# A change to a kernel

A Trainium2 kernel in raw Bass. Each change is traced through the code before it is run; then its result is given, and at the end why.

## The inputs

From the reference program:

~~~python
D_MODEL = 1024
BATCH = 1
SEQ = 512
DEPTH = 2
N_META = 16
CHUNK = 64
EPS = 1e-6
HG_HEADS = 4
HG_DIM = 128
HG_WIDTH = HG_HEADS * HG_DIM
RET_HEADS = 4
RET_DK = 32
RET_DV = 64
RET_QK_WIDTH = RET_HEADS * RET_DK
RET_V_WIDTH = RET_HEADS * RET_DV
ROPE_BASE = 10000.0
LRU_WIDTH = 256
LRU_BLOCKS = 4
LRU_BLOCK = LRU_WIDTH // LRU_BLOCKS
LRU_CONV = 4
LRU_C = 8.0
D_MIX = HG_WIDTH + RET_V_WIDTH + LRU_WIDTH
IN_SIZES = (HG_WIDTH, HG_WIDTH, HG_WIDTH, HG_WIDTH,
            RET_QK_WIDTH, RET_QK_WIDTH, RET_V_WIDTH, RET_V_WIDTH,
            LRU_WIDTH, LRU_WIDTH)
IN_COLS = sum(IN_SIZES)
IN_SPLITS = tuple(int(s) for s in np.cumsum(IN_SIZES)[:-1])
D_FF = 2816
FFN_CONV = 3
N_MIXERS = 2
N_ATTN_LAYERS = (DEPTH + 1) // 2
N_GMLP_LAYERS = DEPTH // 2
DIFF_HEADS = 8
DIFF_HEAD_DIM = D_MODEL // DIFF_HEADS // 2
DIFF_V_DIM = 2 * DIFF_HEAD_DIM
DIFF_QK_WIDTH = DIFF_HEADS * 2 * DIFF_HEAD_DIM
DIFF_V_WIDTH = DIFF_HEADS * DIFF_V_DIM
Q_BLOCK = 128
GMLP_GROUPS = 8
def setup_inputs(seed=0):
    out = dict(first_inputs(seed))
    for name, value in second_inputs(seed + 1).items():
        if name != "x":
            out[name + "_2"] = value
    return out
def setup_inputs(seed=0):
    import zlib
    import numpy as np
    out = dict(_drawn_inputs(seed))
    spreads = {}
    factors = {'lru_gate_a_b': 6.231, 'lru_gate_i_b': 4.59}
    for name, (base, spread) in spreads.items():
        noise = np.random.default_rng([zlib.crc32(name.encode()), seed]).standard_normal(out[name].shape)
        drawn = base * np.exp(spread * noise) if base else spread * noise
        out[name] = __import__('jax').numpy.asarray(drawn.astype(out[name].dtype))
    for name, factor in factors.items():
        out[name] = (out[name] * factor).astype(out[name].dtype)
    return out
~~~

## The kernel

This version passes the check below. Parts that the changes do not touch are left out, as marked.

~~~python
from contextlib import ExitStack
import numpy as np
import concourse.bass as bass
from concourse import mybir
F32 = mybir.dt.float32
F32R = mybir.dt.float32r
ALU = mybir.AluOpType
ACT = mybir.ActivationFunctionType
AX = mybir.AxisListType
ds = bass.ds
P = 128
D = 1024
KD = D // P
META, SEQ = 16, 512
T1 = META + SEQ
# ... lines 16 to 26 left out
HH, RH, RDK, RDV = 4, 4, 32, 64
AH, AD = 8, 64
LAM_INIT = 0.8 - 0.6
# ... lines 30 to 32 left out
MIX_TILES = 26
# ... lines 34 to 37 left out
TILE_RQ, TILE_RK, TILE_RV, TILE_LX, TILE_HF, TILE_HQ, TILE_HI, TILE_RG, TILE_LY, TILE_HG = \
    0, 1, 2, 4, 6, 10, 14, 18, 20, 22
TAPS = 4
# ... lines 41 to 60 left out
COL = {key: n for n, key in enumerate(ROWS)}
NROW_TILES = -(-len(ROWS) // P)
# ... lines 63 to 100 left out
    lg = np.log1p(-np.exp2(-5.0 - np.arange(RH)))
    tabs = []
    for sign, scale in ((1, 1.0), (-1, RDK ** -0.5)):
# ... lines 104 to 133 left out
    at, done = {}, 0
    for h, c in counts.items():
        at[h] = steps[done:done + c]
# ... lines 137 to 143 left out
SMALL_AT = (3, 16, 38)
# ... lines 145 to 148 left out
class Signal:
    def __init__(self, sem, events):
        self.sem = sem
        self.place = {e: n + 1 for n, e in enumerate(events)}
    def at(self, *event):
        return self.place[event]
# ... lines 155 to 160 left out
def build(nc, a, out, upto=99):
    ctx = ExitStack()
    with ctx:
        def sb(name, cols, dt=F32):
            return ctx.enter_context(nc.sbuf_tensor(name, [P, cols], dt))
        def sem(name):
            return ctx.enter_context(nc.semaphore(name))
        h = sb("h", KD * T1)
        xhigh = sb("xhigh", KD * T1, F32R)
        xlow = sb("xlow", KD * T1, F32R)
# ... lines 171 to 174 left out
        fresh = sb("fresh", 2 * T1)
        sqr = sb("sqr", 2 * T1)
        acc = sb("acc", T1)
        rstd = sb("rstd", T1)
        par = sb("par", NROW_TILES * P)
# ... lines 180 to 211 left out
        lamv = rg.sb("lamv", 4 * AD)
        rg = Region("mix")
        XP = T1 + TAPS - 1
        hg_gate = rg.sb("hg_gate", HH * T1)
# ... lines 216 to 219 left out
        ret_gate = rg.sb("ret_gate", 2 * T1)
        lru_gate_at = rg.at
        lru_gate = rg.sb("lru_gate", 2 * T1)
        logf_at = rg.at
        logf = rg.sb("logf", HH * T1)
        kk = rg.sb("kk", HH * T1)
        ro = rg.sb("ro", 2 * T1)
        lh = rg.sb("lh", 2 * T1)
        lr = rg.sb("lr", 2 * T1)
# ... lines 229 to 242 left out
        rv = rg.sb("rv", 2 * T1)
        lx = rg.sb("lx", 2 * XP)
        assert rg.at <= ret_gate_at
        rg = Region("mixr", ret_gate_at)
        rq = rg.sb("rq", T1)
        rk = rg.sb("rk", T1)
# ... lines 249 to 251 left out
        cv = rg.sb("cv", 2 * T1)
# ... lines 253 to 259 left out
        assert rg.at <= lev_at + (2 * 7 * 256 + 512) * 4
# ... lines 261 to 267 stand in the diff
        hidh = rg.sb("hidh", HF * T1, F32R)
# ... lines 269 to 281 left out
        at = rg.sb("at", 2 * T2)
# ... lines 283 to 298 left out
        GA = 11
# ... lines 300 to 313 left out
        big = ctx.enter_context(nc.psum_tensor("big", [P, 2048], F32))
        misc = ctx.enter_context(nc.psum_tensor("misc", [P, 2048], F32))
        BANK = 512
# ... lines 317 to 342 left out
        plan = []
# ... lines 344 to 372 left out
        plan = plan[:upto]
        used = [x for ph in plan for x in ph[2:] for x in (x if isinstance(x, list) else [x])]
        for ph in plan:
# ... lines 376 to 382 left out
        norm_of, tile_of, fill_of, unfresh, gain_of, x_of = {}, {}, {}, {}, {}, {}
        norms, tiles, fills, norm_T, wide_of = 0, 0, 0, [], {}
        for n, ph in enumerate(plan):
            T = T1 if n < 3 else TE if n == 3 else T2
            norm_of[n], tile_of[n] = norms, tiles
            fill_of[n] = fills
            if ph[0] == "final":
                continue
            wide_of[norms] = norms - sum(p[0] == "attn" for p in plan[:n])
# ... lines 392 to 402 stand in the diff
                gain_of[n], x_of[n] = ("mix_norm_2", 1), (xhigh, xlow)
            if ph[0] == "mix":
                tiles += MIX_TILES + 2 * KD
                fills += 4
            elif ph[0] == "attn":
# ... lines 408 to 415 left out
        for n, ph in enumerate(plan):
# ... lines 417 to 419 left out
        par_in, tab_in, gatew_in, lam_in, ws_in = [sem(n) for n in ("par_in", "tab_in", "gatew_in", "lam_in", "ws_in")]
        gate_zero, squares_in, par_in_soft = sem("gate_zero"), sem("squares_in"), sem("par_in_soft")
        x_turned, par_turned = sem("x_turned"), sem("par_turned")
        par_ready, small_step = sem("par_ready"), sem("small_step")
        small_act = sem("small_act")
# ... lines 425 to 428 left out
        slab_done, first_half = sem("slab_done"), sem("first_half")
        tile_out = [sem(f"tile_out{n}") for n in range(2)]
# ... lines 431 to 433 left out
        fresh_ready, xhigh_ready, x_ready = sem("fresh_ready"), sem("xhigh_ready"), sem("x_ready")
# ... lines 435 to 440 left out
        L2 = range(2)
        CH = range(len(CHUNKS))
        UN = range(len(UNITS))
        seq = [list(range(2, 2 + len(LEVELS[c > 0]))) + [0, 1] for c, _ in UNITS]
# ... lines 445 to 450 stand in the diff
        every_unit = [(l, u) for l in L2 for u in UN]
        inner_unit = [x for x in every_unit if UNITS[x[1]][0] < len(CHUNKS) - 1]
        every_chunk = [(l, c) for l in L2 for c in CH]
# ... lines 454 to 494 left out
        rgated = Signal(sem("rgated"), pairs)
        lgated = Signal(sem("lgated"), pairs)
        pad_zero = Signal(sem("pad_zero"), [(l,) for l in L2])
        cv_start = Signal(sem("cv_start"), pairs)
# ... lines 499 to 502 left out
        lru_step = Signal(sem("lru_step"), [(l, p, n) for l in L2 for part in (0, 1) for p in range(2)
                                            for n in (range(4) if part == 0 else range(4, 6))])
# ... lines 505 to 519 left out
        def hc(k, T=T1):
            return h[:, ds(k * T1 + (T1 - T), T)]
        def c1(t, k, n=T1, off=0):
            return t[:, ds(k * T1 + off, n)]
        def c2(t, k, n=T2, off=0):
            return t[:, ds(k * T2 + off, n)]
        def pcol(name, l, k=0):
            c = COL[(name, l, k)]
            return par[:, c:c + 1]
        def pdyn(name, l, k):
            return par[:, ds(COL[(name, l, 0)] + k, 1)]
        def wide(ps, slot, T):
            at0 = slot * 1024 + (BANK - parts(T)[0][1] if T > T2 else 0)
            return ps[:, at0:at0 + T]
# ... lines 534 to 538 left out
        S_LB, S_OML, S_OMLS, S_SP, S_NSP, S_GQ, S_SUB, S_NLAM, S_TMP, S_FG = 0, 8, 16, 24, 28, 32, 33, 34, 36, 56
        def sm(c, n=1):
            return small[:, c:c + n]
        def gain(n, k):
            if plan[n - 1][0] == "final":
                return small[:, ds(S_FG + k, 1)]
            return pdyn(*gain_of[n], k)
# ... lines 546 to 635 left out
        def _(eng):
# ... lines 637 to 643 left out
            def high_of(n):
                if n < n_slabs:
                    st = [s for s in stages if s.base <= n < s.base + s.slabs][0]
                    high_part(st, (n - st.base) % 2, (n - st.base) // 2)
# ... lines 648 to 658 left out
            def squares_of(j, k, s, T):
                eng.activation(c1(sqr, s, T), hc(k, T), ACT.Square).then_inc(squared, 1)
            def split_fresh(n, q, dst):
                eng.wait_ge(fresh_ready, q + 1 - unfresh[n])
                n = dst.shape[-1]
                eng.copy(dst, c1(fresh, q % 2, n)).then_inc(xhigh_ready, 1)
            SMALL_EXPS = ((S_TMP, S_TMP, 8), (S_TMP + 8, S_TMP + 8, 4), (S_TMP + 12, S_TMP + 12, 2))
            for k in range(KD):
                eng.wait_ge(h_loaded, k + 1)
# ... lines 668 to 674 stand in the diff
                    return
                T = norm_T[norm_of[m]]
                final = plan[m - 1][0] == "final"
                eng.wait_ge(tile_out[s], tiles_done)
                squares_free(norm_of[m], k)
# ... lines 680 to 702 left out
            def ffn(n, ph):
                T, drop = norm_T[norm_of[n]], norm_T[norm_of[n]] - kept(n)
                j0 = FFN_AT[n]
                for half in range(2):
# ... lines 707 to 709 left out
                    def body(i, ahead):
# ... lines 711 to 713 left out
                        if ph[0] == "cffn":
# ... lines 715 to 724 left out
                            eng.activation(zu[:, drop:T], wide(big, 1, T)[:, drop:T], ACT.Identity,
                                           bias=pdyn("ffn_conv_b", l, NF + f),
                                           scale=pdyn("ffn_conv_w", l, 2 * 2 * NF + NF + f)).then_inc(z_ready, 1)
# ... lines 728 to 745 left out
# ... lines 746 to 773 stand in the diff
                    b = bcum[:, 256 * (u % 2):256 * (u % 2) + nh * w]
                    g0 = steps.index((l, u, 2))
                    if part == 0:
# ... lines 777 to 782 left out
                    for p in range(0, CUT) if part == 0 else range(CUT, len(seq[u])):
# ... lines 784 to 791 left out
                        if j == 1:
                            for n in range(nh):
                                ins = eng.activation(e[:, n * w:(n + 1) * w], b[:, n * w:(n + 1) * w], ACT.Exp,
# ... lines 795 to 841 left out
                def out_high(c):
# ... lines 843 to 845 left out
                    eng.copy(by_chunk(oph, c), src).then_inc(oph_ready.sem, 1)
                def gate_sigmoid(p):
                    for x, (name, dst) in enumerate((("lru_gate_a_b", lr), ("lru_gate_i_b", li))):
                        eng.wait_ge(gated.sem, gated.at(l, p, "ai"[x]))
                        eng.activation(c1(dst, p), wide(misc, x, T1), ACT.Sigmoid, bias=pcol(name, l, p)
                                       ).then_inc(gsig.sem, 1)
                def ret_copy(c):
                    tk, w = CHUNKS[c]
                    at0 = 2 * BANK
# ... lines 855 to 896 stand in the diff
                for i in range(HH):
# ... lines 898 to 913 stand in the diff
                    eng.wait_ge(rgated.sem if j < 2 else lgated.sem, rgated.at(l, j) if j < 2 else lgated.at(l, j - 2))
                    eng.copy(c1(xhigh, 4 + j), c1(ro, j) if j < 2 else c1(lh, j - 2)).then_inc(xhigh_ready, 1)
# ... lines 916 to 931 stand in the diff
# ... lines 932 to 959 left out
            def attn(n, ph):
                first, outa, outb = ph[2], ph[3], ph[4]
                s0, t0, q0 = first.base, tile_of[n], fill_of[n]
                OB, VX = big[:, BANK:2 * BANK], big[:, 3 * BANK:4 * BANK]
                def leave(j):
                    x, m = ATT_TILES[j]
                    src = wide(big, j % 2, T2)
                    eng.wait_ge(slab_done, s0 + j + 1)
                    if x == 2:
                        if m >= 2:
                            eng.wait_ge(vturned, m - 1)
                        eng.copy(c2(vt, m % 2), src).then_inc(tile_out[j % 2], 1)
                        return
                    back = 2 if x else 3
                    if m >= back:
                        eng.wait_ge(ascored, 3 * (m - back + 1))
                    eng.copy(c2(kt, m % 2) if x else c2(qt, m % 3), src)
                    if m:
                        eng.wait_ge(qkms_done, m)
                    eng.activation(c1(sqr, x, T2), src, ACT.Square).then_inc(tile_out[j % 2], 1)
                def exps(i):
# ... lines 981 to 985 left out
                    for y, b in enumerate(bs):
                        L = (b + 1) * P
# ... lines 988 to 1114 left out
            for n, ph in enumerate(plan):
                if ph[0] == "mix":
                    mix(n, ph)
# ... lines 1118 to 1126 stand in the diff
            step = [0]
            def link(ins):
# ... lines 1129 to 1190 stand in the diff
                    eng.wait_ge(root_step, roots[0] * ROOT_STEPS)
                eng.memset(acc[:, 0:T], 0.0).then_inc(summed, 1)
            def add_squares(j, k, s, T):
                eng.wait_ge(squared, 8 * j + k + 1)
                eng.wait_ge(summed, 9 * j + 1 + k)
                eng.tensor_tensor(acc[:, 0:T], acc[:, 0:T], c1(sqr, s, T), ALU.add).then_inc(summed, 1)
            roots = [0]
            def root(dst, src, eps, done, tmp=acc, ahead=None):
# ... lines 1199 to 1201 left out
                def step(m, ins):
# ... lines 1203 to 1216 left out
            def give(q, write):
                if q >= 2:
                    eng.wait_ge(x_ready, q - 1)
                write(q % 2).then_inc(fresh_ready, 1)
            def split_low(q, high, low):
                eng.wait_ge(xhigh_ready, q + 1)
                n = high.shape[-1]
                eng.tensor_tensor(low, c1(fresh, q % 2, n), high.bitcast(F32), ALU.subtract).then_inc(x_ready, 1)
            def norm_root(j, T):
                eng.wait_ge(ms_done, j + 1)
                root(rcol[:, 0:len(blocks(T))], misc[:, 0:len(blocks(T))], EPS, rstd_ready, rcol2)
                eng.wait_ge(rstd_spread, wide_of[j] + 1)
                eng.tensor_copy(rstd[:, 0:T], by_block(misc, 0, T)).then_inc(rstd_wide, 1)
                eng.wait_ge(rstd_wide, wide_of[j] + 1)
            def low_of(n, k, T):
                xh, xl = x_of[n]
                eng.wait_ge(xhigh_ready, fill_of[n] + k + 1)
                eng.scalar_tensor_tensor(out=c1(xl, k, T), in0=hc(k, T), scalar=gain(n, k),
                                         in1=c1(xh, k, T).bitcast(F32), op0=ALU.mult, op1=ALU.subtract
                                         ).then_inc(x_ready, 1)
            def final_root(j):
                step = [0]
# ... lines 1239 to 1249 left out
                eng.tensor_tensor(rcol[:, 8:12], rcol[:, 0:4], rcol[:, 4:8], ALU.mult).then_inc(rstd_ready, 1)
# ... lines 1251 to 1267 stand in the diff
                eng.tensor_copy(hc(k), misc[:, (k % 2) * 1024 + 496:(k % 2) * 1024 + 1024]).then_inc(h_loaded, 1)
            for k in range(KD):
                add_squares(0, k, k % 2, T1)
            eng.wait_ge(par_turned, NROW_TILES)
# ... lines 1272 to 1277 stand in the diff
                halves_done(st, s, i)
                eng.tensor_tensor(hc(2 * i + s, T), wide(big, s, T), hc(2 * i + s, T), ALU.add
                                  ).then_inc(tile_out[s], 1)
# ... lines 1281 to 1325 left out
            def ffn(n, ph):
# ... lines 1327 to 1329 left out
                for half in range(2):
# ... lines 1331 to 1372 left out
                            eng.scalar_tensor_tensor(out=hc(k, T2), in0=hc(k, T2), scalar=pcol("final_norm_g", None, k),
                                                     in1=by_block(misc, 0, T2), op0=ALU.mult, op1=ALU.mult
                                                     ).then_inc(final_done, 1)
                        eng.wait_ge(final_done, KD)
                    repeat(eng, 1, HF, body)
                    residual(down, n, tile0 + 2 * HF, K, scale=None if conv else 0.5, last=half == 1)
            def mix(n, ph):
                l, first, outa, outb = ph[1], ph[2], ph[3], ph[4]
# ... lines 1381 to 1388 stand in the diff
                    b = bcum[:, 256 * (u % 2):256 * (u % 2) + len(heads) * w]
                    if u >= 2:
                        eng.wait_ge(exp_ready.sem, exp_ready.at(l, u - 2, 1))
                    for n, i in enumerate(heads):
                        ins = eng.tensor_tensor_scan(b[:, n * w:(n + 1) * w], one[:, 0:w],
                                                     logf[:, i * T1 + tk:i * T1 + tk + w], 0.0, ALU.mult, ALU.add)
                    ins.then_inc(scanned.sem, 1)
# ... lines 1396 to 1499 left out
                def rope(x):
# ... lines 1501 to 1508 left out
                    eng.tensor_tensor(t[:, :], t[:, :], rtmp[:, 0:T1], ALU.add).then_inc(rope_step.sem, 1)
                def conv(p):
                    eng.wait_ge(cv_start.sem, cv_start.at(l, p))
                    for m in range(TAPS - 1):
                        if m:
                            eng.wait_ge(cv_step.sem, cv_step.at(l, p, m - 1))
                        eng.scalar_tensor_tensor(out=c1(cv, p), in0=lx[:, p * XP + m:p * XP + m + T1],
# ... lines 1516 to 1522 stand in the diff
                def recurrence(p, part):
                    A, TH, I = c1(la, p), c1(lr, p), c1(li, p)
                    def chain(m, ins):
                        ins.then_inc(lru_step.sem, 1)
                        eng.wait_ge(lru_step.sem, lru_step.at(l, p, m))
# ... lines 1528 to 1557 left out
                def ret_carry(c):
# ... lines 1559 to 1561 left out
                        eng.tensor_copy(rstate[:, :], u).then_inc(rstate_ready.sem, 1)
# ... lines 1563 to 1609 stand in the diff
                    eng.tensor_tensor(c1(xlow, 4 + j), c1(ro, j) if j < 2 else c1(lh, j - 2),
                                      c1(xhigh, 4 + j).bitcast(F32), ALU.subtract).then_inc(x_ready, 1)
                for u in range(LAST):
                    select(u)
                    prep(u + 1, 1)
                    if u + 2 <= LAST:
# ... lines 1616 to 1621 stand in the diff
                        eng.wait_ge(gates_ready.sem, gates_ready.at(l, "ret"))
                        for p in range(2):
                            eng.wait_ge(rnormed.sem, rnormed.at(l, p))
                            eng.tensor_tensor(c1(ro, p), c1(ro, p), c1(ret_gate, p), ALU.mult).then_inc(rgated.sem, 1)
                        eng.wait_ge(gates_ready.sem, gates_ready.at(l, "lru"))
                        for p in range(2):
                            eng.tensor_tensor(c1(lh, p), c1(lh, p), c1(lru_gate, p), ALU.mult).then_inc(lgated.sem, 1)
# ... lines 1629 to 1648 left out
            def attn(n, ph):
                first, outa, outb = ph[2], ph[3], ph[4]
                s0, t0, q0 = first.base, tile_of[n], fill_of[n]
                SX, VX = 3 * BANK, big[:, 3 * BANK:4 * BANK]
# ... lines 1653 to 1762 left out
            def gmlp(n, ph):
# ... lines 1764 to 1852 left out
                for m in range(NG - 5, NG):
                    gate(m)
# ... lines 1855 to 1861 stand in the diff
                    continue
                if ph[0] in ("cffn", "ffn"):
                    if plan[n - 1][0] != "final":
                        norm_root(norm_of[n], norm_T[norm_of[n]])
                elif ph[0] == "attn":
                    pass
# ... lines 1868 to 1876 stand in the diff
            ident = square("identity")
            def slab(s, kc, xh, xl, T, slot, x0=0, width=T1, start=True, stop=True, before=None):
# ... lines 1879 to 1900 left out
            def first_pair(st, tile0, T, q0, width=T1, X=None, n=None, spread=True):
                xh, xl = X or (xhigh, xlow)
                for step in range(KD + LAG):
                    if step in (0, LAG):
                        slab_ready(st.base + step // LAG)
                        slot_free(step // LAG, tile0 // 2)
                    if n is not None and step == MEANS_AT:
                        norm_means(n)
                    if n is not None and spread and step == SPREAD_AT:
                        norm_spread(n)
                    if step < KD:
                        eng.wait_ge(x_ready, q0 + step + 1)
                    for s, k in ((0, step), (1, step - LAG)):
                        if not 0 <= k < KD:
                            continue
                        for y, (w, x) in enumerate(((whigh, xh), (whigh, xl), (wlow, xh))):
                            for c, cn in parts(T):
                                mm = eng.matmul(wide(big, s, T)[:, c:c + cn],
                                                w[:, (s * KC + k) * P:(s * KC + k + 1) * P],
                                                x[:, k * width + c:k * width + c + cn],
                                                start=k == 0 and y == 0, stop=k == KD - 1 and y == 2)
                        if k == KD - 1:
                            mm.then_inc(slab_done, 1)
# ... lines 1924 to 1940 left out
            def norm_means(n):
                j = norm_of[n]
                T = norm_T[j]
                eng.wait_ge(summed, 9 * (j + 1))
                mm = column_means(misc, 0, "mean1024", acc, T)
                if plan[n - 1][0] == "final":
                    eng.wait_ge(summed2, 9)
                    mm = column_means(misc, 4, "mean1024", acc2, T)
                mm.then_inc(ms_done, 1)
            def norm_spread(n):
                j = norm_of[n]
                T = norm_T[j]
                eng.wait_ge(rstd_ready, wide_of[j] + 1)
                mm = row_spread(misc, 0, 0, T)
                if plan[n - 1][0] == "final":
                    mm = row_spread(misc, 1, 8, T)
                mm.then_inc(rstd_spread, 1)
# ... lines 1958 to 2016 left out
            def mix(n, ph):
                l, first, outa, outb = ph[1], ph[2], ph[3], ph[4]
                s0, t0, q0 = first.base, tile_of[n], fill_of[n]
                def tile_wait(i):
                    eng.wait_ge(tile_out[i % 2], (t0 + i) // 2 + 1)
                def tile(i):
                    slab_ready(s0 + i)
                    slot_free(i % 2, (t0 + i) // 2)
                    slab(i % 2, KD, xhigh, xlow, T1, i % 2)
# ... lines 2026 to 2155 left out
                def ret_apply(c):
# ... lines 2157 to 2171 left out
                    if c < len(CHUNKS) - 1:
# ... lines 2173 to 2179 stand in the diff
# ... lines 2180 to 2257 left out
            def attn(n, ph):
                first, outa, outb = ph[2], ph[3], ph[4]
                s0, t0, q0 = first.base, tile_of[n], fill_of[n]
                SX, OB, VX = 3 * BANK, big[:, BANK:2 * BANK], big[:, 3 * BANK:4 * BANK]
# ... lines 2262 to 2287 left out
                def tile_wait(j):
                    eng.wait_ge(tile_out[j % 2], (t0 + j) // 2 + 1)
# ... lines 2290 to 2390 left out
            def gmlp(n, ph):
# ... lines 2392 to 2461 left out
                            out_steps(s, half, range(8 * half, 8 * half + 8))
# ... lines 2463 to 2471 stand in the diff
    from concourse.bass_utils import run_bass_kernel_spmd
# ... lines 2473 to 2481 left out
~~~

## The check

Each version is built for the chip and then run in the instruction-level simulator with its race detector on. The run must end, and the outputs must be finite and agree with the reference within bounds. A version can fail by a data race, a semaphore race, a deadlock, NaN or inf, wrong values, a read of memory that it has not written, or a refusal by the build. The simulator fills memory that was never written with NaN and refuses most reads of bytes that still belong to an earlier tile.

## Change 1, to the kernel above

~~~diff
--- before.py
+++ after.py
@@ -261,7 +261,7 @@
         rg = Region("mixo", logf_at)
         oph = rg.sb("oph", HH * T1, F32R)
         opl = rg.sb("opl", HH * T1, F32R)
-        rtmp, rsqr, htok = acc, sqr, (acc, rstd)
+        rtmp, rsqr, htok = acc, sqr, (acc, lr)
         rg = Region("ffn")
         x2h = rg.sb("x2h", KD * T1, F32R)
         x2l = rg.sb("x2l", KD * T1, F32R)
@@ -392,11 +392,14 @@
             norms += 1
             norm_T.append(T)
             fills += KD
-            unfresh[n] = (KD * sum(p[0] in ("cffn", "ffn") for p in plan[:n]) + 4 * sum(p[0] == "mix" for p in plan[:n])
+            unfresh[n] = (KD * sum(p[0] in ("cffn", "ffn") for p in plan[:n])
+                          + (KD + 4) * sum(p[0] == "mix" for p in plan[:n])
                           + KD * sum(p[0] in ("attn", "gmlp") for p in plan[:n + 1]))
             if ph[0] in ("cffn", "ffn"):
                 gain_of[n] = ("norm_ffn_g", ph[1]) if ph[0] == "cffn" else (f"ffn{ph[1] % 2 + 1}_norm_2", ph[1] // 2)
                 x_of[n] = (x2h, x2l) if plan[n - 1][0] in ("mix", "attn", "gmlp") else (xhigh, xlow)
+            if ph[0] == "mix":
+                gain_of[n], x_of[n] = ("norm_mix_g", ph[1]), (xhigh, xlow)
             if ph[0] == "attn":
                 gain_of[n], x_of[n] = ("mix_norm_2", 0), (xhigh, xlow)
             if ph[0] == "gmlp":
@@ -445,6 +448,8 @@
         steps = [(l, u, j) for l in L2 for u in UN for j in seq[u]]
         fk_ready = Signal(sem("fk_ready"), [(l, i) for l in L2 for i in range(HH)])
         logf_ready = Signal(sem("logf_ready"), [(l,) for l in L2])
+        hf_ready = Signal(sem("hf_ready"), [(l, i) for l in L2 for i in range(HH)])
+        hq_ready = Signal(sem("hq_ready"), [(l, i) for l in L2 for i in range(HH)])
         decay_ready = Signal(sem("decay_ready"), [x for x in steps if x[2] >= 2])
         exp_ready = Signal(sem("exp_ready"), steps)
         lev_ready = Signal(sem("lev_ready"), steps)
@@ -668,7 +673,11 @@
                 squares_free(0, k)
                 squares_of(0, k, k % 2, T1)
             high_of(0)
-            high_of(1)
+            eng.wait_ge(par_ready, NROW_TILES)
+            for k in range(KD):
+                if k == KD // 2:
+                    high_of(1)
+                eng.activation(c1(xhigh, k), hc(k), ACT.Identity, scale=gain(0, k)).then_inc(xhigh_ready, 1)
             def after_residual(n, k, s, tiles_done):
                 m = next_of(n)
                 if m is None:
@@ -746,28 +755,22 @@
             def mix(n, ph):
                 l, first, outa, outb = ph[1], ph[2], ph[3], ph[4]
                 s0, t0, q0 = first.base, tile_of[n], fill_of[n]
-                def begin(i):
+                def ahead(i):
                     high_of(s0 + i + 2)
-                    eng.wait_ge(slab_done, s0 + i + 1)
-                def leave(ins, i):
-                    ins.then_inc(tile_out[i % 2], 1)
-                def tile(i):
-                    begin(i)
-                    src = wide(big, i % 2, T1)
-                    if TILE_HF <= i < TILE_HQ:
-                        f = i - TILE_HF
-                        eng.activation(c1(logf, f), src, ACT.Sigmoid)
-                        leave(eng.activation(c1(kk, f), src, ACT.Sigmoid, scale=-1.0), i)
-                    elif TILE_HQ <= i < TILE_HI:
-                        leave(eng.activation(c1(q, i - TILE_HQ), src, ACT.Silu), i)
-                    elif i in (TILE_LX, TILE_LX + 1):
-                        c = i - TILE_LX
-                        leave(eng.copy(lx[:, c * XP + TAPS - 1:(c + 1) * XP], src), i)
-                    else:
-                        for lo, t, m in ((TILE_HI, v, 4), (TILE_RQ, rq, 1), (TILE_RK, rk, 1), (TILE_RV, rv, 2),
-                                         (TILE_HG, hg_gate, 4), (TILE_RG, ret_gate, 2), (TILE_LY, lru_gate, 2)):
-                            if lo <= i < lo + m:
-                                leave(eng.copy(c1(t, i - lo), src), i)
+                def tile_wait(i):
+                    eng.wait_ge(tile_out[i % 2], (t0 + i) // 2 + 1)
+                def forget_sigmoids(i):
+                    tile_wait(TILE_HF + i)
+                    eng.activation(c1(logf, i), c1(kk, i), ACT.Sigmoid)
+                    eng.activation(c1(kk, i), c1(kk, i), ACT.Sigmoid, scale=-1.0).then_inc(hf_ready.sem, 1)
+                def query_silu(i):
+                    tile_wait(TILE_HQ + i)
+                    eng.activation(c1(q, i), c1(q, i), ACT.Silu).then_inc(hq_ready.sem, 1)
+                def conv_start(p):
+                    tile_wait(TILE_LX + p)
+                    eng.activation(c1(cv, p), lx[:, p * XP + TAPS - 1:(p + 1) * XP], ACT.Identity,
+                                   bias=pcol("lru_conv_b", l, p), scale=pcol("lru_conv_w", l, 2 * (TAPS - 1) + p)
+                                   ).then_inc(cv_start.sem, 1)
                 def exps(u, part):
                     c, heads = UNITS[u]
                     w, nh = CHUNKS[c][1], len(heads)
@@ -855,42 +858,42 @@
                     eng.wait_ge(rapplied.sem, rapplied.at(l, c))
                     eng.copy(ro[:, :].rearrange("p (i t) -> p i t", i=2)[:, :, tk:tk + w],
                              misc[:, at0:at0 + 2 * P].rearrange("p (i t) -> p i t", i=2)[:, :, 0:w]).then_inc(ro_ready.sem, 1)
-                def tile_wait(i):
-                    eng.wait_ge(tile_out[i % 2], (t0 + i) // 2 + 1)
-                for k in range(KD):
-                    split_fresh(n, q0 + k, c1(xhigh, k))
                 for i in range(6):
                     if i == 5:
                         eng.wait_ge(rvturned.sem, rvturned.at(l))
                         eng.copy(rvtok[0:META, 0:256], misc[0:META, 0:256])
                         eng.copy(rvtok[:, 256:1280], misc[:, 256:1280]).then_inc(rvtok_ready.sem, 1)
-                    tile(i)
+                        conv_start(0)
+                    ahead(i)
                     if n == 0 and i < len(SMALL_EXPS):
                         src, dst, cols = SMALL_EXPS[i]
                         eng.wait_ge(small_step, SMALL_AT[i])
                         eng.activation(sm(dst, cols), sm(src, cols), ACT.Exp).then_inc(small_act, 1)
-                for p in range(2):
-                    tile_wait(TILE_LX + p)
-                    eng.activation(c1(cv, p), lx[:, p * XP + TAPS - 1:(p + 1) * XP], ACT.Identity,
-                                   bias=pcol("lru_conv_b", l, p), scale=pcol("lru_conv_w", l, 2 * (TAPS - 1) + p)
-                                   ).then_inc(cv_start.sem, 1)
+                conv_start(1)
                 eng.wait_ge(rkturned.sem, rkturned.at(l))
                 eng.copy(rktok[0:META, 0:P], misc[0:META, 1280:1280 + P])
                 eng.copy(rktok[:, P:5 * P], misc[:, 1280 + P:1280 + 5 * P]).then_inc(rktok_ready.sem, 1)
-                tile(6)
+                ahead(6)
+                forget_sigmoids(0)
                 gate_sigmoid(0)
-                tile(7)
+                ahead(7)
+                forget_sigmoids(1)
                 gate_sigmoid(1)
-                tile(8)
-                tile(9)
+                ahead(8)
+                forget_sigmoids(2)
+                ahead(9)
+                forget_sigmoids(3)
                 for p in range(2):
                     eng.wait_ge(gsig.sem, gsig.at(l, 1, "i"))
                     eng.activation(c1(la, p), c1(lr, p), ACT.Exp, scale=sm(S_NSP + 2 * l + p))
                     eng.activation(c1(lr, p), c1(lr, p), ACT.Tanh, scale=sm(S_SP + 2 * l + p)).then_inc(lru_exp.sem, 1)
                 ret_copy(0)
                 for i in range(10, 14):
-                    tile(i)
+                    ahead(i)
+                    if i > 10:
+                        query_silu(i - 11)
                     ret_copy(i - 9)
+                query_silu(3)
                 for p in range(2):
                     eng.wait_ge(lru_step.sem, lru_step.at(l, p, 3))
                     eng.activation(c1(lr, p), c1(lr, p), ACT.Sqrt).then_inc(lru_root.sem, 1)
@@ -898,16 +901,16 @@
                     eng.wait_ge(fk_ready.sem, fk_ready.at(l, i))
                     ins = eng.activation(c1(logf, i), c1(logf, i), ACT.Ln, bias=sm(S_LB + 4 * l + i))
                 ins.then_inc(logf_ready.sem, 1)
-                tile(14)
+                ahead(14)
                 for p in range(2):
                     eng.wait_ge(rcentred.sem, rcentred.at(l, p))
                     eng.activation(c1(rsqr, p), c1(ro, p), ACT.Square).then_inc(rsq.sem, 1)
-                tile(15)
                 exps(0, 0)
                 exps(0, 1)
-                tile(16)
+                ahead(15)
+                ahead(16)
                 exps(1, 0)
-                tile(17)
+                ahead(17)
                 tokens(0)
                 exps(1, 1)
                 def operand_high(j):
@@ -916,16 +919,15 @@
                 for u in range(LAST):
                     if u + 2 <= LAST:
                         exps(u + 2, 0)
-                    if u == 2:
-                        eng.wait_ge(lru_step.sem, lru_step.at(l, 1, 5))
                     if u < LAST - 1:
-                        tile(18 + u)
+                        ahead(18 + u)
                     else:
                         eng.wait_ge(slab_done, s0 + MIX_TILES)
-                        leave(eng.copy(c1(hg_gate, HH - 1), wide(big, 1, T1)), MIX_TILES - 1)
                         for j in range(4):
                             operand_high(j)
                         high_of(s0 + MIX_TILES + 1)
+                    if u == 1:
+                        eng.wait_ge(lru_step.sem, lru_step.at(l, 1, 5))
                     out_copy(u)
                     tokens(u + 1)
                     if u == LAST - 1:
@@ -1118,9 +1120,6 @@
                     continue
                 if ph[0] == "final":
                     continue
-                T = norm_T[norm_of[n]]
-                for k in range(KD if n not in x_of else 0):
-                    split_fresh(n, fill_of[n] + k, c1(xhigh, k, T))
                 {"cffn": ffn, "ffn": ffn, "attn": attn, "gmlp": gmlp}[ph[0]](n, ph)
         @block.vector
         def _(eng):
@@ -1129,62 +1128,66 @@
                 step[0] += 1
                 ins.then_inc(small_step, 1)
                 eng.wait_ge(small_step, step[0])
-            def small_parameters():
+            def small_parameters(part):
                 lg = [par[:, COL[("hg_lb_logits", l, 0)]:COL[("hg_lb_logits", l, 0)] + 4] for l in L2]
                 tmp = sm(S_TMP, 8)
                 mx = sm(S_TMP + 8, 4)
-                link(eng.tensor_tensor(mx, lg[0], lg[1], ALU.max))
-                link(eng.tensor_tensor(sm(S_TMP, 4), lg[0], mx, ALU.subtract))
-                link(eng.tensor_tensor(sm(S_TMP + 4, 4), lg[1], mx, ALU.subtract))
-                assert step[0] == SMALL_AT[0]
-                eng.wait_ge(small_act, 1)
-                link(eng.tensor_tensor(mx, sm(S_TMP, 4), sm(S_TMP + 4, 4), ALU.add))
-                link(eng.reciprocal(mx, mx))
-                link(eng.tensor_tensor(sm(S_TMP, 4), sm(S_TMP, 4), mx, ALU.mult))
-                link(eng.tensor_tensor(sm(S_TMP + 4, 4), sm(S_TMP + 4, 4), mx, ALU.mult))
-                link(eng.tensor_tensor(sm(S_TMP + 4, 4), sm(S_TMP, 4), sm(S_TMP + 4, 4), ALU.add))
-                link(eng.tensor_tensor(sm(S_LB, 4), sm(S_TMP, 4), sm(S_TMP, 4), ALU.subtract))
-                link(eng.tensor_tensor(sm(S_LB + 4, 4), sm(S_TMP + 4, 4), sm(S_TMP, 4), ALU.subtract))
-                link(eng.tensor_scalar(sm(S_OML, 8), sm(S_LB, 8), -1.0, 1.0, ALU.mult, ALU.add))
-                link(eng.tensor_scalar(sm(S_OMLS, 8), sm(S_OML, 8), float(P) ** -0.5, None, ALU.mult))
                 lam = small[:, S_TMP + 16:S_TMP + 20]
                 y = sm(S_TMP + 8, 4)
                 z = sm(S_TMP, 4)
                 z2 = sm(S_TMP + 4, 4)
-                for l in L2:
-                    c = COL[("lru_lambda", l, 0)]
-                    link(eng.tensor_copy(lam[:, 2 * l:2 * l + 2], par[:, c:c + 2]))
-                link(eng.tensor_scalar(z, lam, -1.0, None, ALU.mult))
-                link(eng.tensor_tensor(y, z, lam, ALU.min))
-                assert step[0] == SMALL_AT[1], step[0]
-                eng.wait_ge(small_act, 2)
-                link(eng.tensor_scalar(sm(S_SP, 4), z, 0.0, None, ALU.max))
-                link(eng.tensor_scalar(z, y, 2.0, None, ALU.add))
-                link(eng.reciprocal(z, z))
-                link(eng.tensor_tensor(z, z, y, ALU.mult))
-                link(eng.tensor_tensor(z2, z, z, ALU.mult))
-                terms = [1.0 / k for k in range(15, 1, -2)]
-                link(eng.tensor_scalar(y, z2, terms[0], None, ALU.mult))
-                for t in terms[1:]:
-                    link(eng.scalar_tensor_tensor(out=y, in0=y, scalar=t, in1=z2, op0=ALU.add, op1=ALU.mult))
-                link(eng.scalar_tensor_tensor(out=y, in0=y, scalar=1.0, in1=z, op0=ALU.add, op1=ALU.mult))
-                link(eng.scalar_tensor_tensor(out=y, in0=y, scalar=2.0, in1=sm(S_SP, 4), op0=ALU.mult, op1=ALU.add))
-                link(eng.tensor_scalar(sm(S_SP, 4), y, 8.0, None, ALU.mult))
-                link(eng.tensor_scalar(sm(S_NSP, 4), y, -8.0, None, ALU.mult))
-                link(eng.scalar_tensor_tensor(out=sm(S_GQ), in0=pcol("attn_q_norm_2", 0), scalar=AD ** -0.5,
-                                              in1=pcol("attn_k_norm_2", 0), op0=ALU.mult, op1=ALU.mult))
-                link(eng.tensor_scalar(sm(S_SUB), pcol("attn_subln_2", 0), 1.0 - LAM_INIT, None, ALU.mult))
-                eng.wait_ge(lam_in, 64)
-                for k in range(2):
-                    x0, x1 = (lamv[:, (2 * k + i) * AD:(2 * k + i + 1) * AD] for i in range(2))
-                    link(eng.tensor_tensor(x0, x0, x1, ALU.mult))
-                    link(eng.tensor_reduce(sm(S_TMP + 12 + k), x0, AX.X, ALU.add))
-                assert step[0] == SMALL_AT[2], step[0]
-                eng.wait_ge(small_act, 3)
-                fg, f1 = (par[:, COL[key]:COL[key] + KD] for key in (("final_norm_g", None, 0), ("ffn1_norm_2", 0, 0)))
-                link(eng.tensor_tensor(sm(S_FG, KD), fg, f1, ALU.mult))
-                link(eng.tensor_tensor(sm(S_NLAM), sm(S_TMP + 13), sm(S_TMP + 12), ALU.subtract))
-                link(eng.tensor_scalar(sm(S_NLAM), sm(S_NLAM), LAM_INIT, None, ALU.subtract))
+                if part == 0:
+                    link(eng.tensor_tensor(mx, lg[0], lg[1], ALU.max))
+                    link(eng.tensor_tensor(sm(S_TMP, 4), lg[0], mx, ALU.subtract))
+                    link(eng.tensor_tensor(sm(S_TMP + 4, 4), lg[1], mx, ALU.subtract))
+                    assert step[0] == SMALL_AT[0]
+                if part == 1:
+                    eng.wait_ge(small_act, 1)
+                    link(eng.tensor_tensor(mx, sm(S_TMP, 4), sm(S_TMP + 4, 4), ALU.add))
+                    link(eng.reciprocal(mx, mx))
+                    link(eng.tensor_tensor(sm(S_TMP, 4), sm(S_TMP, 4), mx, ALU.mult))
+                    link(eng.tensor_tensor(sm(S_TMP + 4, 4), sm(S_TMP + 4, 4), mx, ALU.mult))
+                    link(eng.tensor_tensor(sm(S_TMP + 4, 4), sm(S_TMP, 4), sm(S_TMP + 4, 4), ALU.add))
+                    link(eng.tensor_tensor(sm(S_LB, 4), sm(S_TMP, 4), sm(S_TMP, 4), ALU.subtract))
+                    link(eng.tensor_tensor(sm(S_LB + 4, 4), sm(S_TMP + 4, 4), sm(S_TMP, 4), ALU.subtract))
+                    link(eng.tensor_scalar(sm(S_OML, 8), sm(S_LB, 8), -1.0, 1.0, ALU.mult, ALU.add))
+                    link(eng.tensor_scalar(sm(S_OMLS, 8), sm(S_OML, 8), float(P) ** -0.5, None, ALU.mult))
+                    for l in L2:
+                        c = COL[("lru_lambda", l, 0)]
+                        link(eng.tensor_copy(lam[:, 2 * l:2 * l + 2], par[:, c:c + 2]))
+                    link(eng.tensor_scalar(z, lam, -1.0, None, ALU.mult))
+                    link(eng.tensor_tensor(y, z, lam, ALU.min))
+                    assert step[0] == SMALL_AT[1], step[0]
+                if part == 2:
+                    eng.wait_ge(small_act, 2)
+                    link(eng.tensor_scalar(sm(S_SP, 4), z, 0.0, None, ALU.max))
+                    link(eng.tensor_scalar(z, y, 2.0, None, ALU.add))
+                    link(eng.reciprocal(z, z))
+                    link(eng.tensor_tensor(z, z, y, ALU.mult))
+                    link(eng.tensor_tensor(z2, z, z, ALU.mult))
+                    terms = [1.0 / k for k in range(15, 1, -2)]
+                    link(eng.tensor_scalar(y, z2, terms[0], None, ALU.mult))
+                    for t in terms[1:]:
+                        link(eng.scalar_tensor_tensor(out=y, in0=y, scalar=t, in1=z2, op0=ALU.add, op1=ALU.mult))
+                    link(eng.scalar_tensor_tensor(out=y, in0=y, scalar=1.0, in1=z, op0=ALU.add, op1=ALU.mult))
+                    link(eng.scalar_tensor_tensor(out=y, in0=y, scalar=2.0, in1=sm(S_SP, 4), op0=ALU.mult, op1=ALU.add))
+                    link(eng.tensor_scalar(sm(S_SP, 4), y, 8.0, None, ALU.mult))
+                    link(eng.tensor_scalar(sm(S_NSP, 4), y, -8.0, None, ALU.mult))
+                    link(eng.scalar_tensor_tensor(out=sm(S_GQ), in0=pcol("attn_q_norm_2", 0), scalar=AD ** -0.5,
+                                                  in1=pcol("attn_k_norm_2", 0), op0=ALU.mult, op1=ALU.mult))
+                    link(eng.tensor_scalar(sm(S_SUB), pcol("attn_subln_2", 0), 1.0 - LAM_INIT, None, ALU.mult))
+                    eng.wait_ge(lam_in, 64)
+                    for k in range(2):
+                        x0, x1 = (lamv[:, (2 * k + i) * AD:(2 * k + i + 1) * AD] for i in range(2))
+                        link(eng.tensor_tensor(x0, x0, x1, ALU.mult))
+                        link(eng.tensor_reduce(sm(S_TMP + 12 + k), x0, AX.X, ALU.add))
+                    assert step[0] == SMALL_AT[2], step[0]
+                if part == 3:
+                    eng.wait_ge(small_act, 3)
+                    fg, f1 = (par[:, COL[key]:COL[key] + KD] for key in (("final_norm_g", None, 0), ("ffn1_norm_2", 0, 0)))
+                    link(eng.tensor_tensor(sm(S_FG, KD), fg, f1, ALU.mult))
+                    link(eng.tensor_tensor(sm(S_NLAM), sm(S_TMP + 13), sm(S_TMP + 12), ALU.subtract))
+                    link(eng.tensor_scalar(sm(S_NLAM), sm(S_NLAM), LAM_INIT, None, ALU.subtract))
             def clear_sum(j, T):
                 if j:
                     eng.wait_ge(ms_done, j)
@@ -1251,17 +1254,6 @@
                 eng.wait_ge(rstd_spread, wide_of[j] + 1)
                 eng.tensor_copy(rstd[:, 0:T2], by_block(misc, 1, T2)).then_inc(rstd_wide, 1)
                 eng.wait_ge(rstd_wide, wide_of[j] + 1)
-            def norm(n, name, l):
-                j, q0 = norm_of[n], fill_of[n]
-                T = norm_T[j]
-                norm_root(j, T)
-                for k in range(KD + 1):
-                    if k < KD:
-                        give(q0 + k, lambda s: eng.scalar_tensor_tensor(
-                            out=c1(fresh, s, T), in0=hc(k, T), scalar=pcol(name, l, k), in1=rstd[:, 0:T],
-                            op0=ALU.mult, op1=ALU.mult))
-                    if k:
-                        split_low(q0 + k - 1, c1(xhigh, k - 1, T), c1(xlow, k - 1, T))
             clear_sum(0, T1)
             for k in range(KD):
                 eng.wait_ge(x_turned, k + 1)
@@ -1272,6 +1264,8 @@
             for n in range(NROW_TILES):
                 eng.tensor_copy(par[:, n * P:(n + 1) * P], misc[:, n * P:(n + 1) * P]).then_inc(par_ready, 1)
             eng.wait_ge(par_ready, NROW_TILES)
+            for k in range(KD):
+                low_of(0, k, T1)
             def halves_done(st, s, i):
                 eng.wait_ge(slab_done if s else first_half, (st.base if s else st.half) + i + 1)
             def partial_tile(st, T, i, s):
@@ -1381,8 +1375,19 @@
                 s0, t0, q0 = first.base, tile_of[n], fill_of[n]
                 def tile_wait(i):
                     eng.wait_ge(tile_out[i % 2], (t0 + i) // 2 + 1)
-                eng.memset(lx[:, :].rearrange("p (c t) -> p c t", c=2)[:, :, 0:TAPS - 1], 0.0).then_inc(pad_zero.sem, 1)
                 one = square("one")
+                def scale(i):
+                    eng.wait_ge(slab_done, s0 + i + 1)
+                    dst = None
+                    for lo, t, m in ((TILE_RQ, rq, 1), (TILE_RK, rk, 1), (TILE_RV, rv, 2), (TILE_HF, kk, 4),
+                                     (TILE_HQ, q, 4), (TILE_HI, v, 4), (TILE_RG, ret_gate, 2),
+                                     (TILE_LY, lru_gate, 2), (TILE_HG, hg_gate, 4)):
+                        if lo <= i < lo + m:
+                            dst = c1(t, i - lo)
+                    if dst is None:
+                        c = i - TILE_LX
+                        dst = lx[:, c * XP + TAPS - 1:(c + 1) * XP]
+                    eng.tensor_tensor(dst, wide(big, i % 2, T1), rstd[:, 0:T1], ALU.mult).then_inc(tile_out[i % 2], 1)
                 def scan(u):
                     c, heads = UNITS[u]
                     tk, w = CHUNKS[c]
@@ -1516,7 +1521,7 @@
                                                  scalar=pcol("lru_conv_w", l, 2 * m + p), in1=c1(cv, p),
                                                  op0=ALU.mult, op1=ALU.add).then_inc(cv_step.sem, 1)
                 def forget(i):
-                    tile_wait(TILE_HF + i)
+                    eng.wait_ge(hf_ready.sem, hf_ready.at(l, i))
                     eng.tensor_scalar(c1(logf, i), c1(logf, i), sm(S_OML + 4 * l + i), F_MIN, ALU.mult, ALU.max)
                     eng.tensor_scalar(c1(kk, i), c1(kk, i), sm(S_OMLS + 4 * l + i), None, ALU.mult
                                       ).then_inc(fk_ready.sem, 1)
@@ -1563,47 +1568,66 @@
                     else:
                         eng.wait_ge(rstate_ready.sem, rstate_ready.at(l, c - 1))
                         eng.tensor_tensor(rstate[:, :], u, rstate[:, :], ALU.add).then_inc(rstate_ready.sem, 1)
+                for i in range(4):
+                    if n == 0:
+                        small_parameters(i)
+                    scale(i)
+                eng.memset(lx[:, :].rearrange("p (c t) -> p c t", c=2)[:, :, 0:TAPS - 1], 0.0).then_inc(pad_zero.sem, 1)
                 rope(0)
                 rope(1)
                 ret_query(0)
+                scale(4)
                 conv(0)
+                scale(5)
                 conv(1)
-                for i in range(3):
-                    forget(i)
+                scale(6)
+                scale(7)
+                forget(0)
+                scale(8)
+                forget(1)
                 ret_mask(0)
                 ret_query(1)
-                forget(3)
+                scale(9)
+                forget(2)
                 ret_carry(0)
                 ret_mask(1)
                 ret_query(2)
+                forget(3)
                 recurrence(0, 0)
+                scale(10)
                 ret_carry(1)
                 ret_mask(2)
                 ret_query(3)
                 recurrence(1, 0)
+                scale(11)
                 ret_carry(2)
                 ret_mask(3)
                 ret_query(4)
+                scale(12)
                 ret_carry(3)
                 ret_mask(4)
+                scale(13)
                 for p in range(2):
                     recurrence(p, 1)
+                scale(14)
                 for p in range(2):
                     eng.wait_ge(rmean.sem, rmean.at(l, p))
                     eng.tensor_tensor(c1(ro, p), c1(ro, p), wide(misc, p, T1), ALU.subtract).then_inc(rcentred.sem, 1)
                 eng.wait_ge(logf_ready.sem, logf_ready.at(l))
-                for i in range(HH):
-                    tile_wait(TILE_HQ + i)
+                eng.wait_ge(hq_ready.sem, hq_ready.at(l, HH - 1))
                 prep(0, 0)
                 prep(0, 1)
                 eng.wait_ge(rvar.sem, rvar.at(l))
                 root(rcol[:, 0:20], misc[:, 0:20], EPS, rrstd.sem, rcol2)
+                scale(15)
                 prep(1, 0)
                 for p in range(2):
                     eng.wait_ge(rspread.sem, rspread.at(l, p))
                     eng.scalar_tensor_tensor(out=c1(ro, p), in0=c1(ro, p), scalar=pcol("ret_norm_g", l),
                                              in1=by_block(misc, p, T1), op0=ALU.mult, op1=ALU.mult
                                              ).then_inc(rnormed.sem, 1)
+                scale(16)
+                scale(17)
                 qo, ta, To = q0 + KD, t0 + MIX_TILES, T1 if l == 0 else TE
                 def operand_low(j):
                     eng.wait_ge(xhigh_ready, qo + j + 1)
@@ -1616,6 +1640,7 @@
                         prep(u + 2, 0)
                     if UNITS[u][0] < len(CHUNKS) - 1:
                         carry(u)
+                    scale(18 + u)
                     if u % 2 == 0:
                         out_root(u // 2)
                     if u == 6:
@@ -1855,7 +1880,6 @@
                     low(m - 1)
                 low(NG - 1)
                 residual(sa, n, t0 + 2 * NG, T2, bias=lambda k: pdyn("gmlp_b_out_2", 0, k), per_tile=2, late=1)
-            names = {"mix": "norm_mix_g", "cffn": "norm_ffn_g"}
             for n, ph in enumerate(plan):
                 if ph[0] == "final":
                     final_root(norm_of[n])
@@ -1868,9 +1892,7 @@
                 elif ph[0] == "gmlp":
                     norm_root(norm_of[n], norm_T[norm_of[n]])
                 else:
-                    norm(n, names[ph[0]], ph[1])
-                if n == 0:
-                    small_parameters()
+                    norm_root(norm_of[n], norm_T[norm_of[n]])
                 {"mix": mix, "cffn": ffn, "ffn": ffn, "attn": attn, "gmlp": gmlp}[ph[0]](n, ph)
         @block.tensor
         def _(eng):
@@ -2173,7 +2195,7 @@
                         mm = eng.matmul(misc[:, 3 * BANK:3 * BANK + 256], rktok[0:w, c * P:(c + 1) * P],
                                         rvtok[0:w, c * 256:(c + 1) * 256], start=True, stop=True)
                     mm.then_inc(rapplied.sem, 1)
-                first_pair(first, t0, T1, q0)
+                first_pair(first, t0, T1, q0, n=n)
                 tile(2)
                 tile(3)
                 rotate()
@@ -2463,9 +2485,6 @@
                 repeat(eng, 0, KD // 2 - 1, two)
             for n, ph in enumerate(plan):
                 if ph[0] != "final":
-                    if n not in x_of:
-                        norm_means(n)
-                        norm_spread(n)
                     {"mix": mix, "cffn": ffn, "ffn": ffn, "attn": attn, "gmlp": gmlp}[ph[0]](n, ph)
 def kernel(upto=99, **inputs):
     import concourse.bacc as bacc
~~~

### Trace

1. The diff in order.
 - `htok` becomes `(acc, lr)`.
 - `unfresh` counts `KD + 4` per earlier mix; mix enters `gain_of` and `x_of` with `norm_mix_g`.
 - New semaphores `hf_ready` and `hq_ready`.
 - Scalar preamble: `high_of(0)`, wait `par_ready`, then eight gain activations into `xhigh`, with `high_of(1)` at k=4.
 - Scalar mix: `tile` is replaced by `ahead`, `forget_sigmoids`, `query_silu` and `conv_start`; the `lru_step` wait moves from u==2 to u==1.
 - Vector: `small_parameters` in four parts, `norm` gone, `low_of(0, k, T1)` added; `scale(i)` evacuates `big` times `rstd`, and the `lx` memset moves.
 - Tensor: `first_pair(..., n=n)`; the standalone `norm_means` and `norm_spread` go.

2. Algebra. Matmuls now take `h*gain`, and `scale` multiplies each column by `rstd`. The factor depends only on the token, so it commutes with the contraction. Sigmoid and Silu must see scaled values: `forget_sigmoids` reads `kk` and `query_silu` reads `q`, both after `scale`. `logf` is made from `kk` before `kk` is overwritten on the same in-order queue. The conv bias is added from scaled `lx`. Values are preserved.

3. Does `gain(0, k)` pick the wrong row? It tests `plan[n - 1][0]` with n=0, which is `plan[-1]`. The old Tensor loop called `norm_means(0)`, which makes the same test and, if true, waits for `summed2` 9 at the start, which would have stopped the passing kernel. So the last phase is not "final", and `pdyn("norm_mix_g", l, k)` is used, after `par_ready`.

4. Counts for `fresh`. With mix no longer giving, each mix makes 8 plus 4 fills that bypass `fresh`: exactly `KD + 4`. Mix at n=0 and n=2 increments `xhigh_ready` 8 times, in the preamble or through the residual path selected by `x_of`, then 4 by `operand_high`. The residual bodies are left out; existing ffn phases use that same path with `xhigh` and `xlow`. At n=1 the ffn reads `x2h`/`x2l`, so filling `xhigh` for n=2 during its residual touches nothing it reads.

5. Start. Scalar fills `xhigh` 0..3, converts slab 1, fills 4..7. Vector `low_of` waits `xhigh_ready` k+1 and gives `x_ready` 1..8. Tensor takes step 0 at `x_ready` 1. Could means written to `misc` strike the parameter rows still being copied? `low_of` follows `eng.wait_ge(par_ready, NROW_TILES)`, so any `MEANS_AT` of at least 1 is behind that copy; the constant is left out. `norm_root` on Vector follows the eight lows, and nothing earlier in `first_pair` needs it, so no cycle. `scale(0)` comes after `rstd_wide`. `tile(2)` waits `tile_out[0]`, so later `misc` writes follow the `rstd` copy.

6. Small parameters. Vector runs part 0 (3 steps), scale 0, part 1 (to 16), scale 1, part 2 (to 38), scale 2, part 3. Scalar runs `ahead(0)`, exp at 3, `ahead(1)`, exp at 16, `ahead(2)`, exp at 38. `ahead(2)` prepares slab 4 and needs slab 2 finished, which needs `scale(0)` and slab 2 converted by `ahead(0)`: both earlier. `lamv` is an overlay: old Scalar wrote `rq` and `rk` before the second exp released its readers, so those targets were already ahead of them. `scale(2)` now follows part 2. Parts only define `lg`, `tmp`, `mx`, `lam`, `y`, `z` and `z2` again; the links stay.

7. Middle waits. `conv_start(0)` waits tile 4; on Vector `scale(4)` precedes `conv(0)`, which waits `cv_start` 0. `conv_start(1)` waits `scale(5)`, after `conv(0)`. Slab 5 was converted by `ahead(3)`. `forget_sigmoids(0)` waits `scale(6)`; `forget(0)` waits `hf_ready` after `scale(7)`, whose slab was converted by `ahead(5)`. `forget_sigmoids(3)` waits `scale(9)`, placed before `forget(3)` and `recurrence(0, 0)`, whose exponentials come later on Scalar. `query_silu(3)` waits `scale(13)`, before the second recurrence half needing `lru_root`. No Scalar/Vector cycle appears.

8. Is a Tensor cycle possible? `scale(9)` follows `ret_mask(0)`, `scale(10)` follows `ret_mask(1)`, and `scale(15)` follows the `rvar` wait. Tensor must issue score 0 before tile 11, score 1 before tile 12 and the variance before tile 17. That order is left out; the old Scalar put `ret_copy(0)` before leaving tile 10 and the square before leaving tile 15, which fits but does not prove it. This stays a residual risk.

9. Overlays. `scale(18)` and 19 write `ret_gate` over `rq` and `rk`. `slab_done` of those tiles follows all earlier Tensor reads, since the Trainium skill's PSUM page says matmuls complete in program order. `scale(20)` needed the old u==2 wait on Scalar; Vector's own `recurrence` is now in front of it. `kk` at `scale(6)` follows `conv(1)`.

10. `lr` as `htok[1]`. Nine units fit one for chunk 0 and two for each later chunk, so the second buffer is first needed at u=1. The wait for `lru_step.at(l, 1, 5)` now sits just before `out_copy(1)`. `rstd` had to be vacated, as `scale(25)` still reads it at u=7. `lr` lies above `logf` and `kk`, so `oph`/`opl` do not meet it.

11. Last trips. `range(LAST)` with LAST=8 gives scales 18..25: 26 tiles, 13 per `tile_out` parity, as before. `ahead(24)` converts slab 26 and `high_of(s0 + MIX_TILES + 1)` slab 27. Gate code on Scalar lies in left-out lines, and the old code used `tile_wait` even for its own `lx` tiles.

12. Legality. `scale` has one PSUM and one SBUF input on Vector, which the VectorE rules allow; outputs are 4-byte in SBUF. `Identity` with a `[P, 1]` scale is legal.

13. Weighing. No printed line gives a fault. The riskiest new access is `lr` as token buffer, closed by the moved wait at u==1; the largest unknown is Tensor order against the scales at 9, 10 and 15, where a failure would be a deadlock. The forecast is a pass.

Verdict before the run: it passes the check (chance of passing: 69 in 100).

### Result

The version passed the check. It also gave the right result on a Trainium2 chip.

## Why change 1 passed

A near version failed with a data race:

~~~text
RaceCondition: Single-core race (core 0)
WRITE(xhigh) without proper synchronization with prior op READ(xhigh) which is PE instruction #1670, but this WRITE is only synchronized with PE instructions through #1641.
Prior Instruction I-13129 :  PE Matmult out=[dt.float32@big_set+1272:[[2048, 128], [1, 264]]] in=[dt.float32r@xhigh_set+2112:[[4224, 128], [1, 264]], dt.float32r@wlow_set+1920:[[2816, 128], [1, 128]]] start_tensor_calc=False stop_tensor_calc=False tile_size=(128, 128) tile_position=(0, 0) 
[cut]
~~~

From that version to this one:

~~~diff
--- before.py
+++ after.py
@@ -923,4 +923,5 @@
                         ahead(18 + u)
                     else:
+                        eng.wait_ge(slab_done, s0 + MIX_TILES)
                         for j in range(4):
                             operand_high(j)
~~~

The easiest place to break is the last trip of the Scalar loop, u = 7, with `LAST` = 8. `operand_high(0)` there copies into `c1(xhigh, 4)`, while tile 25 still takes `xhigh` as its moving operand.

The old branch waited on `slab_done` for its own copy of `hg_gate` out of `big`. That copy moved to Vector as `scale(25)`, so the wait looks spare. It also guards `xhigh`, and the change keeps `eng.wait_ge(slab_done, s0 + MIX_TILES)` ahead of the `operand_high` loop.

Nothing else printed covers it. `operand_high` otherwise waits for `rgated` or `lgated`. The printed gating stands under `if u == 6:` on Vector, before `scale(25)`.

The near version lacks just this line. Its message names a read of `xhigh_set+2112`, which is block 4 of 528 columns. `wlow_set+1920` is block 15 = 11 + 4, slot 1, k = 4. `big_set+1272` is 1024 + 248, also slot 1, the slot of odd tile 25. The write is likely `operand_high(0)`; the message prints no instruction for it. `operand_low` waits for `xhigh_ready`, so it stands behind the same line.

The rule, from the message and the code: a Scalar overwrite of `xhigh` needs a wait covering Tensor's last read. The pass was seen in the simulator and on the chip.

The trace in hindsight. The forecast was right, but the deciding place was missed. Step 11 walks the last trip and counts 26 scales and slabs 26 and 27, without asking what keeps `operand_high` off `xhigh` while tile 25 reads it. Step 13 instead calls `lr` the riskiest access. Step 8 left Tensor's order open on left-out lines; the pass settles that no deadlock arises at scales 9, 10 and 15. Step 10 guessed the units and the use of `htok` from left-out lines; no race was reported there. Steps 4 and 5 left the residual bodies and `MEANS_AT` unseen.

To carry over. When a PSUM copy moves from one engine to another, list what the wait in front of it also guarded: here `slab_done` kept Scalar's later write of `xhigh` behind Tensor's last read of it.
